# Neighbourhood attention block: when the spread softmax inverses are taken out of the shared PSUM bank, and the semaphores around that step

A Trainium2 kernel in raw Bass, reviewed for correctness before it was run.

## The reference

~~~python
import jax, jax.numpy as jnp
from jax import lax
import numpy as np
D_MODEL = 1024
BATCH = 1
SEQ = 1024
DEPTH = 2
GRID_W = 64
CTX_LEN = 256
N_MIXERS = 3
Q_BLOCK = 128
ROPE_THETA = 10000.0
NORM_EPS = 1e-6
GQA_HEAD_DIM = 128
GQA_HEADS = D_MODEL // GQA_HEAD_DIM
GQA_KV_HEADS = GQA_HEADS // 4
GQA_GROUP = GQA_HEADS // GQA_KV_HEADS
GQA_WIDTH = GQA_HEADS * GQA_HEAD_DIM
GQA_KV_WIDTH = GQA_KV_HEADS * GQA_HEAD_DIM
GQA_PROJ = 2 * GQA_WIDTH + 2 * GQA_KV_WIDTH
NA_HEAD_DIM = 64
NA_HEADS = D_MODEL // NA_HEAD_DIM
NA_WIDTH = NA_HEADS * NA_HEAD_DIM
NA_KH = 8
NA_KW = 16
NA_PROJ = 4 * NA_WIDTH
MLA_HEADS = 8
MLA_Q_LORA = 512
MLA_KV_LORA = 256
MLA_NOPE = 128
MLA_ROPE = 64
MLA_V = 128
MLA_WIDTH = MLA_HEADS * MLA_V
MLA_PROJ = MLA_Q_LORA + MLA_KV_LORA + MLA_ROPE + MLA_WIDTH
kernel_name = 'hybrid_gqa_natten_mla_prefix_dit'
def rms_norm(x, g):
    xf = x.astype(jnp.float32)
    y = xf * lax.rsqrt(jnp.mean(xf * xf, axis=-1, keepdims=True) + NORM_EPS)
    return (y * g.astype(jnp.float32)).astype(x.dtype)
def axial_rope_tables(n_tok, rot_dim):
    n_freq = rot_dim // 4
    inv = ROPE_THETA ** (-jnp.arange(n_freq, dtype=jnp.float32) / n_freq)
    t = jnp.arange(n_tok)
    row = (t // GRID_W).astype(jnp.float32)
    col = (t % GRID_W).astype(jnp.float32)
    ang_r = row[:, None] * inv
    ang_c = col[:, None] * inv
    ang = jnp.concatenate([ang_r, ang_r, ang_c, ang_c], axis=-1)
    return jnp.cos(ang), jnp.sin(ang)
def apply_axial_rope(x, cos, sin):
    n_freq = x.shape[-1] // 4
    bshape = (cos.shape[0],) + (1,) * (x.ndim - 3) + (cos.shape[1],)
    xs = x.reshape(x.shape[:-1] + (2, 2, n_freq))
    rot = jnp.concatenate([-xs[..., 1:2, :], xs[..., 0:1, :]], axis=-2).reshape(x.shape)
    return x * cos.reshape(bshape).astype(x.dtype) + rot * sin.reshape(bshape).astype(x.dtype)
def blocked_attention(q, k, v, scale):
    b, n_q = q.shape[:2]
    nb = n_q // Q_BLOCK
    qb = jnp.moveaxis(q.reshape((b, nb, Q_BLOCK) + q.shape[2:]), 1, 0)
    def one_block(q_blk):
        s = jnp.einsum('bqkgd,bnkd->bkgqn', q_blk, k, preferred_element_type=jnp.float32) * scale
        p = jax.nn.softmax(s, axis=-1).astype(v.dtype)
        return jnp.einsum('bkgqn,bnkd->bqkgd', p, v)
    o = lax.map(one_block, qb)
    return jnp.moveaxis(o, 0, 1).reshape((b, n_q) + o.shape[3:])
def gqa_axial_mixer(h_lat, h_ctx, w_in, q_g, k_g, w_out, cos, sin, need_ctx):
    def project(h):
        b, n = h.shape[:2]
        q, k, v, g = jnp.split(h @ w_in, [GQA_WIDTH, GQA_WIDTH + GQA_KV_WIDTH, GQA_WIDTH + 2 * GQA_KV_WIDTH], axis=-1)
        q = rms_norm(q.reshape(b, n, GQA_KV_HEADS, GQA_GROUP, GQA_HEAD_DIM), q_g)
        k = rms_norm(k.reshape(b, n, GQA_KV_HEADS, GQA_HEAD_DIM), k_g)
        v = v.reshape(b, n, GQA_KV_HEADS, GQA_HEAD_DIM)
        return q, k, v, g
    q_l, k_l, v_l, g_l = project(h_lat)
    q_c, k_c, v_c, g_c = project(h_ctx)
    q_l = apply_axial_rope(q_l, cos, sin)
    k_l = apply_axial_rope(k_l, cos, sin)
    scale = GQA_HEAD_DIM ** -0.5
    o_l = blocked_attention(q_l, jnp.concatenate([k_c, k_l], axis=1), jnp.concatenate([v_c, v_l], axis=1), scale)
    y_l = (o_l.reshape(h_lat.shape[:2] + (GQA_WIDTH,)) * jax.nn.silu(g_l)) @ w_out
    if not need_ctx:
        return y_l, None
    o_c = blocked_attention(q_c, k_c, v_c, scale)
    y_c = (o_c.reshape(h_ctx.shape[:2] + (GQA_WIDTH,)) * jax.nn.silu(g_c)) @ w_out
    return y_l, y_c
def neighbourhood_mixer(h_lat, h_ctx, w_in, rpb, w_out, need_ctx):
    b, n = h_lat.shape[:2]
    rows = n // GRID_W
    kh = min(NA_KH, rows)
    kw = NA_KW
    def project(h):
        q, k, v, g = jnp.split(h @ w_in, [NA_WIDTH, 2 * NA_WIDTH, 3 * NA_WIDTH], axis=-1)
        sh = h.shape[:2] + (NA_HEADS, NA_HEAD_DIM)
        return q.reshape(sh), k.reshape(sh), v.reshape(sh), g
    q_l, k_l, v_l, g_l = project(h_lat)
    q_c, k_c, v_c, g_c = project(h_ctx)
    grid = (b, rows, GRID_W, NA_HEADS, NA_HEAD_DIM)
    qg, kg, vg = q_l.reshape(grid), k_l.reshape(grid), v_l.reshape(grid)
    scale = NA_HEAD_DIM ** -0.5
    row_start = jnp.clip(jnp.arange(rows) - kh // 2, 0, rows - kh)
    col_idx = jnp.clip(jnp.arange(GRID_W) - kw // 2, 0, GRID_W - kw)[:, None] + jnp.arange(kw)
    col_off = col_idx - jnp.arange(GRID_W)[:, None] + (NA_KW - 1)
    def row_block(r):
        rs = row_start[r]
        q_r = lax.dynamic_index_in_dim(qg, r, axis=1, keepdims=False)
        k_win = lax.dynamic_slice_in_dim(kg, rs, kh, axis=1)[:, :, col_idx]
        v_win = lax.dynamic_slice_in_dim(vg, rs, kh, axis=1)[:, :, col_idx]
        row_off = rs + jnp.arange(kh) - r + (NA_KH - 1)
        bias = rpb[:, row_off[None, :, None], col_off[:, None, :]]
        s_loc = jnp.einsum('bqhd,biqjhd->bhqij', q_r, k_win, preferred_element_type=jnp.float32) * scale + bias
        s_ctx = jnp.einsum('bqhd,bchd->bhqc', q_r, k_c, preferred_element_type=jnp.float32) * scale
        s = jnp.concatenate([s_loc.reshape(b, NA_HEADS, GRID_W, kh * kw), s_ctx], axis=-1)
        p = jax.nn.softmax(s, axis=-1).astype(v_l.dtype)
        p_loc = p[..., :kh * kw].reshape(b, NA_HEADS, GRID_W, kh, kw)
        p_ctx = p[..., kh * kw:]
        return jnp.einsum('bhqij,biqjhd->bqhd', p_loc, v_win) + jnp.einsum('bhqc,bchd->bqhd', p_ctx, v_c)
    o = lax.map(row_block, jnp.arange(rows))
    o = jnp.moveaxis(o, 0, 1).reshape(b, n, NA_WIDTH)
    y_l = (o * jax.nn.silu(g_l)) @ w_out
    if not need_ctx:
        return y_l, None
    o_c = blocked_attention(q_c[:, :, :, None, :], k_c, v_c, scale)
    y_c = (o_c.reshape(h_ctx.shape[:2] + (NA_WIDTH,)) * jax.nn.silu(g_c)) @ w_out
    return y_l, y_c
def mla_mixer(h_lat, h_ctx, w_in, q_g, kv_g, w_uq, w_ukv, w_out, cos, sin, need_ctx):
    def project(h, use_rope):
        b, n = h.shape[:2]
        c_q, c_kv, k_r, g = jnp.split(h @ w_in, [MLA_Q_LORA, MLA_Q_LORA + MLA_KV_LORA, MLA_Q_LORA + MLA_KV_LORA + MLA_ROPE], axis=-1)
        q = (rms_norm(c_q, q_g) @ w_uq).reshape(b, n, MLA_HEADS, MLA_NOPE + MLA_ROPE)
        kv = (rms_norm(c_kv, kv_g) @ w_ukv).reshape(b, n, MLA_HEADS, MLA_NOPE + MLA_V)
        q_nope, q_rope = q[..., :MLA_NOPE], q[..., MLA_NOPE:]
        k_nope, v = kv[..., :MLA_NOPE], kv[..., MLA_NOPE:]
        k_r = k_r[:, :, None, :]
        if use_rope:
            q_rope = apply_axial_rope(q_rope, cos, sin)
            k_r = apply_axial_rope(k_r, cos, sin)
        q = jnp.concatenate([q_nope, q_rope], axis=-1)
        k = jnp.concatenate([k_nope, jnp.broadcast_to(k_r, (b, n, MLA_HEADS, MLA_ROPE))], axis=-1)
        return q, k, v, g
    q_l, k_l, v_l, g_l = project(h_lat, True)
    q_c, k_c, v_c, g_c = project(h_ctx, False)
    scale = (MLA_NOPE + MLA_ROPE) ** -0.5
    o_l = blocked_attention(q_l[:, :, :, None, :], jnp.concatenate([k_c, k_l], axis=1), jnp.concatenate([v_c, v_l], axis=1), scale)
    y_l = (o_l.reshape(h_lat.shape[:2] + (MLA_WIDTH,)) * jax.nn.silu(g_l)) @ w_out
    if not need_ctx:
        return y_l, None
    o_c = blocked_attention(q_c[:, :, :, None, :], k_c, v_c, scale)
    y_c = (o_c.reshape(h_ctx.shape[:2] + (MLA_WIDTH,)) * jax.nn.silu(g_c)) @ w_out
    return y_l, y_c
def setup_inputs(seed: int = 0) -> dict:
    key = jax.random.key(seed)
    ks = jax.random.split(key, 24)
    f32 = jnp.float32
    D = D_MODEL
    n_a = len(range(0, DEPTH, N_MIXERS))
    n_b = len(range(1, DEPTH, N_MIXERS))
    n_c = len(range(2, DEPTH, N_MIXERS))
    def dense(k, shape):
        return jax.random.normal(k, shape, f32) * shape[-2] ** -0.5
    def gain(k, shape):
        return 1.0 + 0.05 * jax.random.normal(k, shape, f32)
    return {
        'x': jax.random.normal(ks[0], (BATCH, SEQ, D), f32),
        'c': jax.random.normal(ks[1], (BATCH, D), f32),
        'ctx': jax.random.normal(ks[2], (BATCH, CTX_LEN, D), f32),
        'c_ctx': jax.random.normal(ks[3], (D,), f32),
        'mod_w': 0.5 * dense(ks[4], (DEPTH, D, 3 * D)),
        'mod_b': 0.01 * jax.random.normal(ks[5], (DEPTH, 3 * D), f32),
        'norm_g': gain(ks[6], (DEPTH, D)),
        'final_g': gain(ks[7], (D,)),
        'ga_w_in': dense(ks[8], (n_a, D, GQA_PROJ)),
        'ga_q_g': gain(ks[9], (n_a, GQA_HEAD_DIM)),
        'ga_k_g': gain(ks[10], (n_a, GQA_HEAD_DIM)),
        'ga_w_out': dense(ks[11], (n_a, GQA_WIDTH, D)),
        'na_w_in': dense(ks[12], (n_b, D, NA_PROJ)),
        'na_rpb': 0.1 * jax.random.normal(ks[13], (n_b, NA_HEADS, 2 * NA_KH - 1, 2 * NA_KW - 1), f32),
        'na_w_out': dense(ks[14], (n_b, NA_WIDTH, D)),
        'mla_w_in': dense(ks[15], (n_c, D, MLA_PROJ)),
        'mla_q_g': gain(ks[16], (n_c, MLA_Q_LORA)),
        'mla_kv_g': gain(ks[17], (n_c, MLA_KV_LORA)),
        'mla_w_uq': dense(ks[18], (n_c, MLA_Q_LORA, MLA_HEADS * (MLA_NOPE + MLA_ROPE))),
        'mla_w_ukv': dense(ks[19], (n_c, MLA_KV_LORA, MLA_HEADS * (MLA_NOPE + MLA_V))),
        'mla_w_out': dense(ks[20], (n_c, MLA_WIDTH, D)),
    }
def reference(x, c, ctx, c_ctx, mod_w, mod_b, norm_g, final_g,
              ga_w_in, ga_q_g, ga_k_g, ga_w_out,
              na_w_in, na_rpb, na_w_out,
              mla_w_in, mla_q_g, mla_kv_g, mla_w_uq, mla_w_ukv, mla_w_out):
    n_lat = x.shape[1]
    cos_a, sin_a = axial_rope_tables(n_lat, GQA_HEAD_DIM)
    cos_m, sin_m = axial_rope_tables(n_lat, MLA_ROPE)
    xc = ctx
    for i in range(DEPTH):
        kind, j = i % N_MIXERS, i // N_MIXERS
        need_ctx = i < DEPTH - 1
        shift, scale, gate = jnp.split(jax.nn.silu(c) @ mod_w[i] + mod_b[i], 3, axis=-1)
        shift_c, scale_c, gate_c = jnp.split(jax.nn.silu(c_ctx) @ mod_w[i] + mod_b[i], 3, axis=-1)
        h = rms_norm(x, norm_g[i]) * (1.0 + scale[:, None]) + shift[:, None]
        hc = rms_norm(xc, norm_g[i]) * (1.0 + scale_c) + shift_c
        if kind == 0:
            y, yc = gqa_axial_mixer(h, hc, ga_w_in[j], ga_q_g[j], ga_k_g[j], ga_w_out[j], cos_a, sin_a, need_ctx)
        elif kind == 1:
            y, yc = neighbourhood_mixer(h, hc, na_w_in[j], na_rpb[j], na_w_out[j], need_ctx)
        else:
            y, yc = mla_mixer(h, hc, mla_w_in[j], mla_q_g[j], mla_kv_g[j], mla_w_uq[j], mla_w_ukv[j], mla_w_out[j], cos_m, sin_m, need_ctx)
        x = x + gate[:, None] * y
        if need_ctx:
            xc = xc + gate_c * yc
    return rms_norm(x, final_g)
_drawn_inputs = setup_inputs
def setup_inputs(seed=0):
    import zlib
    import numpy as np
    out = dict(_drawn_inputs(seed))
    spreads = {}
    factors = {'ctx': 3.382, 'mod_b': 8.0, 'norm_g': 8.0, 'ga_q_g': 8.0, 'ga_k_g': 8.0, 'na_rpb': 8.0}
    for name, (base, spread) in spreads.items():
        noise = np.random.default_rng([zlib.crc32(name.encode()), seed]).standard_normal(out[name].shape)
        drawn = base * np.exp(spread * noise) if base else spread * noise
        out[name] = __import__('jax').numpy.asarray(drawn.astype(out[name].dtype))
    for name, factor in factors.items():
        out[name] = (out[name] * factor).astype(out[name].dtype)
    return out
~~~

## The kernel before

This version failed with a data race:

~~~text
PsumBankConflict: PSUM bank conflict (core 0): Activation READ(nO) and the earlier PE WRITE(nO) both use PSUM bank 5, partitions 0-31, and nothing orders them: the earlier instruction is PE instruction #7034 and engine Activation is only synchronized with PE instructions through #7028. Two engines may not access one 2048-byte PSUM bank within the same 32-partition quadrant at the same time, reads included and whether or not their bytes overlap (here partitions 0-127 on PE and 0-127 on Activation): the bank is one single-ported RAM per partition and the hardware does not arbitrate. On trn2 the NEFF runs to completion and NRT reports TRAINIUM_NC_ERROR_TYPE_PSUM_COLLISION (NRT_EXEC_COMPLETED_WITH_ERR, code 1004), a colliding read can return corrupted data and a colliding Activation or DVE write is mostly dropped; measured for every pairing of a PE write, an Activation read or write and a DVE read or write in one block, clean across quadrants and across banks. Order the two with a semaphore wait, or put them on different banks. (neuron-cc's scheduler fences such pairs, in a pass concourse does not run; Tile serializes the accesses to each PSUM bank.)
Prior Instruction I-15078 :  PE Matmult out=[dt.float32@nO_set+640:[[1024, 128], [1, 128]]] in=[dt.float32r@npt_lo_14409_set+2432:[[3072, 128], [1, 128]], dt.float32r@v_strip_14407_set+896:[[3072, 128], [1, 128]]] start_tensor_calc=False stop_tensor_calc=True tile_size=(128, 128) tile_position=(0, 0)  update:S[n_pv]++1
[cut]
~~~

Parts that the change does not touch are left out, as marked.

~~~python
from contextlib import ExitStack, contextmanager
import numpy as np
import concourse.bass as bass
from concourse import mybir
ALU = mybir.AluOpType
ACT = mybir.ActivationFunctionType
F32 = mybir.dt.float32
F32R = mybir.dt.float32r
I32 = mybir.dt.int32
AX = mybir.AxisListType.X
P = 128
D = 1024
KT = D // P
NCTX, NLAT = 256, 1024
T = NCTX + NLAT
TT = T // P
CT = NCTX // P
GRID_W = 64
EPS = 1e-6
THETA = 10000.0
HD = 128
QH, KVH = 8, 2
GROUP = QH // KVH
NH, ND = 16, 64
KH, KW = 8, 16
ROWS = NLAT // GRID_W
MASKED = -1e30
SEED = 1.8352579e-20
BIAS_ROWS, BIAS_W = 2 * KH - 1, 2 * GRID_W - 1
STRIPS, HALVES = 4, 2
STRIP_W, KEY_W = GRID_W // STRIPS, 2 * KW
STRIP_KEYS = ROWS * KEY_W
KEY_ROWS = 12
LOCAL = KEY_ROWS * KEY_W
NKEYS = LOCAL + NCTX
KINDS = 3
KIND = (0, 1, 1, 2)
FIRST_COL = (0, 8, 24, 32)
PAIRS = NH // 2
UNITS = STRIPS * PAIRS
STEPS = 4 * UNITS
ALL_CHUNKS = [(0, NCTX), (NCTX, 512), (NCTX + 512, 512)]
LAT_CHUNKS = [(NCTX, 512), (NCTX + 512, 512)]
# ... lines 44 to 57 left out
AREA_H = (0, 80)
AREA_X = (80, 120)
AREA_MID = (120, 160)
AREA_W = (160, 199)
AREA_QKV = (80, 160)
AREA_SCRATCH = (120, 140)
AREA_TABLES = (184, 200)
AREA_STAGE = (184, 199)
AREA_CONST = (203.5, 207)
class Core:
    BASE = 17 * 1024
# ... lines 69 to 81 left out
    def ps(self, name, shape):
        return self.stack.enter_context(self.nc.psum_tensor(name, shape, F32))
    def sem(self, name):
        self.sems.append(self.nc.alloc_semaphore(name=name))
        return self.sems[-1]
    @contextmanager
    def block(self):
# ... lines 89 to 95 left out
        for sem in old:
            self.nc.release_semaphore(sem)
# ... lines 98 to 112 left out
class NormSteps:
    PARTS = [(0, NCTX, 1), (NCTX, NLAT, 0)]
# ... lines 115 to 125 left out
    def reciprocals(self, dve):
        dve.wait_ge(self.rooted, 1)
        dve.reciprocal(self.inv[:, :], self.root[:, :]).then_inc(self.recd, 1)
    def spread_inverses(self, pe):
        pe.wait_ge(self.recd, 1)
# ... lines 131 to 176 left out
class SideVectors:
# ... lines 178 to 191 left out
    def product(self, pe, g):
# ... lines 193 to 200 left out
        last.then_inc(self.mm, 1)
    def take_row(self, eng, u, copy):
        eng.wait_ge(self.mm, 2 * u + 2)
        if u >= len(self.row):
            eng.wait_ge(self.turned, u + 1 - len(self.row))
        copy(self.row[u % len(self.row)][:, :], self.banks[u % len(self.banks)][:, :]).then_inc(self.rows, 1)
    def turn(self, pe, u):
        pe.wait_ge(self.rows, u + 1)
# ... lines 209 to 286 left out
def norm_and_first_projections(c, io, consts, xt, hi, lo, mod, cols, first, wbuf, qk, kd, khi, klo, vhi, vlo, inv, q_split, w):
# ... lines 288 to 290 left out
    NQK, N = QH + KVH, QH + KVH + KT
    G0, V0 = (QH + KVH + KVH) * HD, (QH + KVH) * HD
    RING = 6
    with c.scope(AREA_SCRATCH):
# ... lines 295 to 321 left out
        BESIDE = len(beside.halves)
# ... lines 323 to 329 left out
        GROUPS = (2, 0, 1)
# ... lines 331 to 348 left out
        with c.block() as block:
# ... lines 350 to 514 left out
            def _(act):
                def high(n):
                    act.wait_ge(loaded, 16 * (n // 2))
                    half = slice((n % 2) * P, (n % 2 + 1) * P)
                    act.copy(whi[:, :, half], raw[:, :, half]).then_inc(w_hi, 1)
                def take(m):
                    bank = 3 * (m % 2)
# ... lines 522 to 536 left out
                def key_high(h):
                    act.wait_ge(done, QH + h + 1)
                    act.copy(khi[:, h, :], kd[:, h, :]).then_inc(khd, 1)
                act.wait_ge(s_vec, 16 * 6)
                act.activation(vec[0:16, :], vec[0:16, :], ACT.Silu).then_inc(silu, 1)
                for t in range(TT):
                    act.wait_ge(turned_x, 2 * t + 1)
                    act.copy(xt[:, 0:4, t * P:(t + 1) * P],
                             tps[:, 0, :].rearrange("p (k q) -> p k q", k=4)).then_inc(taken[0], 1)
                    if t:
# ... lines 547 to 553 left out
                for n in range(N):
# ... lines 555 to 561 left out
                    if n == NQK - 1:
                        act.wait_ge(summed, NQK)
                        act.copy(rows[0:64, :], sums[0:64, :]).then_inc(rows_out, 1)
                        act.copy(rows[64:96, 0:NCTX], sums[64:96, 0:NCTX]).then_inc(rows_out, 1)
                        act.wait_ge(turned, 1)
                        spots = rb[:, :].rearrange("p (b g) -> p b g", b=4)
                        act.activation(inv[:, :, CT:].rearrange("p m (g b) -> p b g m", g=2),
                                       spots[:, :, 0:64].rearrange("p b (g m) -> p b g m", g=2)[:, :, :, 0:NQK],
                                       ACT.Sqrt, bias=consts["eps"][:, :], scale=1.0 / HD)
                        act.activation(inv[:, :, 0:CT].rearrange("p m b -> p b m"), spots[:, 0:CT, 64:64 + NQK],
                                       ACT.Sqrt, bias=consts["eps"][:, :], scale=1.0 / HD).then_inc(rooted, 1)
                    if n == N - 2:
                        act.wait_ge(loaded, 16 * (N // 2))
                        act.wait_ge(cosd, NQK)
                        act.wait_ge(sind, NQK)
                        act.copy(vwhi[:, :, :], raw[:, :, :]).then_inc(vw_hi, 1)
                act.wait_ge(beside.turned, BESIDE)
                key_high(0)
                key_high(1)
                act.wait_ge(vw_lo, 1)
                act.wait_ge(done, 1)
                act.copy(q_split[0][:, NCTX:NCTX + 512], qk[:, 0, NCTX:NCTX + 512]).then_inc(q0h, 1)
                for t in range(TT):
                    act.wait_ge(vmm, t + 1)
                    act.copy(vhi[:, t, :], ps[:, t % RING, 0:256]).then_inc(v_hi, 1)
            @block.vector
            def _(dve):
# ... lines 589 to 636 left out
                for n in range(N):
# ... lines 638 to 643 left out
                    if n == NQK:
                        dve.wait_ge(rooted, 1)
                        dve.reciprocal(inv[:, :, :], inv[:, :, :]).then_inc(recd, 1)
                    if 1 <= n <= QH:
                        rotate(n - 1)
# ... lines 649 to 692 left out
BIAS_FILLS = sum(len(bias_gaps(f, r)) for f in range(HALVES) for r in range(8))
# ... lines 694 to 714 left out
GQA_TILES = [(NCTX + P * j, T) for j in range(NLAT // P)] + [(P * j, NCTX) for j in range(CT)]
GQA_N = len(GQA_TILES)
GQA_GROUPS = GQA_N // 2
S_RING = 5
# ... lines 719 to 721 left out
CHUNKS_BEFORE = [sum(len(key_chunks(q)) for q in range(p)) for p in range(GQA_N + 1)]
CHUNKS = CHUNKS_BEFORE[-1]
# ... lines 724 to 740 left out
def grouped_attention(c, io, consts, qk, khi, klo, vhi, vlo, inv_qk, q_split, wa, w_out):
# ... lines 742 to 746 left out
    with c.scope(AREA_H, (170, 171)):
# ... lines 748 to 753 left out
        g = c.sb("gate_in", [P, T])
        inv = c.sb("inv_sums", [P, 256])
        mx, sums = c.sb("mx", [P, 5, 3]), c.sb("sums", [P, GQA_N, 3])
        top = c.sb("mx_raw", [P, 5])
        nm, tot, rec = c.sb("nm", [P, 5]), c.sb("tot", [P, GQA_N]), c.sb("rec", [P, GQA_N])
        S, TB, O = c.ps("S", [P, S_RING, 512]), c.ps("TB", [P, 2, 512]), c.ps("O", [P, 512])
        q_hi, q_lo = c.sem("gq_hi"), c.sem("gq_lo")
        qkd, mxd, nmd, expd = c.sem("g_scores"), c.sem("g_max"), c.sem("g_negmax"), c.sem("g_exp")
        topd = c.sem("g_max_raw")
        totd, recd, gated, invd = c.sem("g_total"), c.sem("g_recip"), c.sem("g_gated"), c.sem("g_inv")
        td, hid, lod = c.sem("g_turned"), c.sem("g_pt_hi"), c.sem("g_pt_lo")
        pvd, od, gl = c.sem("g_pv"), c.sem("g_out"), c.sem("g_gate_in")
        filled, spaced, tabled = c.sem("bias_filled"), c.sem("bias_spaced"), c.sem("bias_tabled")
        def pt(p):
# ... lines 768 to 780 left out
        LAG = 3
        PRODUCT = 2 + LAG
        OUT = PRODUCT + 2
        TAIL = OUT - 1
# ... lines 785 to 789 left out
        with c.block() as block:
# ... lines 791 to 811 left out
            def _(pe):
# ... lines 813 to 832 left out
                def product(h, kv, gr, second, k):
# ... lines 834 to 838 left out
                    if 0 in blocks:
                        at_least(pe, lod, CHUNKS, h, chunk_no(2 * gr + 1, len(key_chunks(q)) - 1))
                        at_least(pe, recd, GQA_GROUPS, h, gr)
                        at_least(pe, od, GQA_GROUPS, h, gr - 1)
                        for s in range(2):
                            pe.transpose(O[:, 256 + s * P:256 + (s + 1) * P],
# ... lines 845 to 847 left out
                    for t in blocks:
# ... lines 849 to 852 left out
                        if t == n - 1:
                            last.then_inc(pvd, 1)
                def body(h, kv, kvp, tail=False):
                    prev = kvp is not None
# ... lines 857 to 869 left out
            def _(dve):
# ... lines 871 to 896 left out
                def out(h, gr):
                    head = h - 1 if gr < 0 else h
                    tok = GQA_TILES[(2 * gr) % GQA_N][0]
                    at_least(dve, pvd, GQA_GROUPS, h, gr)
                    dve.tensor_copy(inv[:, :], O[:, 256:512]).then_inc(invd, 1)
                    at_least(dve, invd, GQA_GROUPS, h, gr)
                    dve.tensor_tensor(qk[:, bass.ds(head, 1), tok:tok + 256].rearrange("p a n -> p (a n)"),
                                      O[:, 0:256], inv[:, :], ALU.mult).then_inc(od, 1)
                def body(h, kv, kvp, tail=False):
                    prev = kvp is not None
# ... lines 907 to 925 left out
            def _(act):
                def q_high(h, piece, no, user, users_head):
                    a, n = piece
                    at_least(act, qkd, CHUNKS, users_head, user)
                    act.copy(qhi[:, a:a + n], qk[:, bass.ds(h, 1), a:a + n].rearrange("p a n -> p (a n)")).then_inc(q_hi, 1)
                def exps(h, p, k):
                    a, n = key_chunks(p)[k]
# ... lines 933 to 939 left out
                def high(h, p, k):
# ... lines 941 to 943 left out
                    if k == 0:
                        at_least(act, pvd, GQA_GROUPS, h, pt_user_before(p))
                    hi, _ = pt(p)
                    act.copy(hi[:, a // P:(a + n) // P, :],
                             TB[:, no % 2, 0:n].rearrange("p (b q) -> p b q", q=P)).then_inc(hid, 1)
                def body(h, kv, kvp, tail=False):
# ... lines 950 to 969 left out
            def _(pool):
# ... lines 971 to 975 left out
                def gate(h, gr):
# ... lines 977 to 979 left out
                    at_least(pool, gl, 1, 16 * head, 15)
                    at_least(pool, od, GQA_GROUPS, h, gr)
                    pool.tensor_tensor(o, o, g[:, tok:tok + 256], ALU.mult).then_inc(gated, 1)
                def body(h, kv, kvp, tail=False):
# ... lines 984 to 1003 left out
PSUM_BANKS = 8
PAIRS2 = [(kind, 2 * i) for i in range(KT // 2) for kind in "qg"] + [("k", 2 * i) for i in range(KT // 2)]
DIRECT = 2
# ... lines 1007 to 1012 left out
NOPS = OP0[NP2]
OP_OF = [(j, r, name) for j in range(NP2) for r, name in enumerate(pair_ops(j))]
SLOTS = 5
# ... lines 1016 to 1024 left out
ITEM_DMAS = [{"q": 4, "k": 4, "g": 1}[kind] for kind, _ in PAIRS2 for _ in range(4 if kind == "k" else 2)]
# ... lines 1026 to 1031 left out
def out_and_second_projections(c, io, consts, mod, qk, hi, lo, wa, w1, keys, bias0, w_out, w, w_out1):
    nc = c.nc
    ORDER = [*range(CT, TT), *range(CT)]
    N = TT
# ... lines 1036 to 1044 left out
    with c.scope((203, 203.5)):
        ss, root, inv = c.sb("x1_sums", [P, N]), c.sb("x1_root", [P, N]), c.sb("x1_inv", [P, N])
    with c.scope((120, 152)):
        wb_hi, wb_lo = c.sb("w_out_hi_b", [P, 4, D], F32R), c.sb("w_out_lo_b", [P, 4, D], F32R)
# ... lines 1049 to 1086 left out
    with c.scope():
# ... lines 1088 to 1130 left out
        PLACE = (0, 2, 1)
# ... lines 1132 to 1139 left out
        MOVING = {"A11": (part_of_h(hi, 0, 0), part_of_h(lo, 0, 0)), "A12": (part_of_h(hi, 1, 0), part_of_h(lo, 1, 0)),
                  "S4": (part_of_h(hi, 1, 1), part_of_h(lo, 1, 1)), "A22": (t4_hi, t4_lo), "S1": (t1_hi, t1_lo),
                  "S2": (t2_hi, t2_lo), "S3": (t3_hi, t3_lo)}
        BANK_RING = (0, 1, 3, 4, 5, 2)
# ... lines 1144 to 1151 left out
        VB = D // 256
        V_RING = (2, 0, 1, 6, 3, 7)
# ... lines 1154 to 1168 left out
        with c.block() as block:
# ... lines 1170 to 1458 left out
            def _(act):
                def o_high(n):
                    if n >= 2:
                        act.wait_ge(mm, n - 1)
                    act.copy(o_hi[:, n % 2, :, :], qk[:, :, tokens(n)]).then_inc(ohd, 1)
                def w_high(k):
                    act.wait_ge(wl[k], 16)
                    act.copy(wb_hi[:, k, :], wb_raw[:, k, :]).then_inc(whd, 1)
                def gate_row(s):
                    act.wait_ge(gt, s + 1)
                    if s:
                        act.wait_ge(td, N - CT)
                    act.copy(gate[:, :], ps[:, 6:8, :].rearrange("p a n -> p (a n)")).then_inc(gd, 1)
                def norm(n):
                    act.wait_ge(x1d, n + 1)
# ... lines 1474 to 1477 left out
                    act.wait_ge(rcd, n + 1)
                    act.activation(work(n), x_tile(n), ACT.Copy, scale=inv[:, n:n + 1]).then_inc(xnd, 1)
                def scale(n):
                    s = 1 if ORDER[n] < CT else 0
# ... lines 1482 to 1500 left out
                def cast(o):
# ... lines 1502 to 1509 left out
                    else:
                        act.wait_ge(summed, combos_before(o) + 1)
                        from_ = wsum[:, o % SLOTS, :, :]
                    act.copy(whi[:, o % SLOTS, :, :], from_).then_inc(w2h, 1)
                def keep(j):
                    act.wait_ge(mm2, OP0[j] + 1)
                    if j > DIRECT:
                        consumed(act, j - 1, 0, 0)
                    act.copy(part1[:, :], bank(j, 0)).then_inc(kept, 1)
                def high(j, i, f):
                    kind = PAIRS2[j][0]
# ... lines 1521 to 1534 left out
                    else:
                        for s in range(STRIPS):
                            last = act.copy(stage[:, PLACE[slot], 256 * s:256 * s + 256].rearrange("p (r w) -> p r w", w=KEY_W),
                                            strip_keys(from_, s))
                        last.then_inc(outh, 1)
                def high_ctx(j, i):
                    n = 2 * keys_before(j) + i
                    act.wait_ge(mm2, OP0[j] + (4 if i == 0 else 8))
                    if n:
                        act.wait_ge(cst, 64 * n)
                    act.copy(cstage[:, 0, :], ps[:, 6 + i, 0:NCTX]).then_inc(cth, 1)
                def v_high(i):
                    act.wait_ge(vld[i % 2], 16 * (i // 2 + 1))
                    if i == 0:
                        act.wait_ge(mm2, OP0[NP2 - 1] + 3)
                    if i > 1:
                        act.wait_ge(vmm, (i - 1) * TT)
                    act.copy(v_buffers(i)[1][:, :, :], v_buffers(i)[0][:, :, :]).then_inc(vh, 1)
                act.wait_ge(t1s, 3)
                act.copy(t1_hi[:, :, :], t1_raw[:, :, :]).then_inc(t1h, 1)
                for j, r, name in OP_OF:
                    o, t, kind = OP0[j] + r, j - DIRECT, PAIRS2[j][0]
# ... lines 1557 to 1579 left out
                    if o == 2:
                        act.wait_ge(t2s, 2)
                        act.copy(t2_hi[:, :, :], t2_raw[:, :, :]).then_inc(t2h, 1)
                    if o == 4:
                        act.wait_ge(t4s, 2)
                        act.copy(t4_hi[:, :, :], t4_raw[:, :, :]).then_inc(t4h, 1)
                    if o == 7:
                        act.wait_ge(t3s, 2)
                        act.copy(t3_hi, t3_raw).then_inc(t3h, 1)
                high(NP2 - 1, 0, 1)
                high_ctx(NP2 - 1, 1)
                high(NP2 - 1, 1, 0)
                for u in range(VB * TT):
# ... lines 1593 to 1595 left out
                    if u == 3:
                        act.wait_ge(g1t, 1)
                        act.copy(gate1[:, :], ps[:, 4:6, :].rearrange("p a n -> p (a n)")).then_inc(g1d, 1)
                    act.wait_ge(vmm, u + 1)
                    if u >= 3:
                        act.wait_ge(vst[u % 3], v_stored_by(u))
                    act.copy(vstage[:, u % 3, :].rearrange("p (a y z) -> p a y z", a=2, y=4)[:, :, 0:4:3, :],
                             ps[:, V_RING[u % len(V_RING)], 0:256].rearrange("p (a y z) -> p a y z", a=2, y=2)).then_inc(voh, 1)
            @block.vector
            def _(dve):
# ... lines 1606 to 1623 left out
                def reciprocal(n):
                    dve.wait_ge(rtd, n + 1)
                    dve.reciprocal(inv[:, n:n + 1], root[:, n:n + 1]).then_inc(rcd, 1)
                def low(n):
                    dve.wait_ge(hid, n + 1)
# ... lines 1629 to 1848 left out
KQ = 2 * STRIP_KEYS + 4 * 256
KQ_IN = 2 * STRIP_KEYS + 2 * 256
def neighbourhood_and_out(c, io, consts, keys, bias0, w_hi, w_lo):
    nc = c.nc
    with c.scope((0, 80), (112, 134.5)):
        kc = keys[:, 0:NH * NCTX].rearrange("p (h n) -> p h n", h=NH)
        kq = keys[:, NH * NCTX:].rearrange("p (s n) -> p s n", s=2)
        with c.place((112, 134.5)):
            g, both0 = c.sb("gate_in1", [P, 2, 256]), c.sb("n_rec_both0", [P, HALVES, 2, 64])
            bias = [bias0, *(c.sb(f"bias_set{i}", [P, HALVES, NKEYS]) for i in (1, 2))]
            prob = c.sb("nprob", [P, 3, NKEYS])
            inv, o = (c.sb(f"n_{x}", [P, 256]) for x in ("inv", "o"))
        with c.place((205.5, 207)):
            both = [both0, c.sb("n_rec_both1", [P, HALVES, 2, 64])]
        vs = c.sb("v_strip", [P, 2, 6, 256], F32R)
        pthi, ptlo = c.sb("npt_hi", [P, 2, 12, P], F32R), c.sb("npt_lo", [P, 2, 12, P], F32R)
        ohi, olo = c.sb("on_hi", [P, 2, PAIRS, 256], F32R), c.sb("on_lo", [P, 2, PAIRS, 256], F32R)
        half = consts["silu_pad"][:, :, :].rearrange("p k n -> p (k n)")
        x, work, gain = c.sb("x_strip", [P, D]), c.sb("x_work", [P, D]), c.sb("final_gain", [P, D])
        nm, sums, rec, ss, mean, rinv, newton = (consts["selector"][:, 8 * i:8 * i + 8] for i in range(7))
    with c.scope():
        S, TB = c.ps("nS", [P, 2, 512]), c.ps("nTB", [P, 2, 512])
        O, acc = c.ps("nO", [P, 2, 512]), c.ps("nacc", [P, 2, 512])
        turnd = c.sem("q_swapped")
        gl, zero = c.sem("gain_in"), c.sem("bias_zeroed")
        qkl, vl = [c.sem(f"qk_in{i}") for i in range(2)], [c.sem(f"v_in{i}") for i in range(2)]
        bl = [c.sem(f"bias_in{i}") for i in range(3)]
        qkd, mxd, expd, recd, td, hid, lod = (c.sem(x_) for x_ in (
            "n_scores", "n_max", "n_exp", "n_recip", "n_turned", "n_pt_hi", "n_pt_lo"))
        pvd, halfd, invd, sumd, gid, od, ohd, old = (c.sem(x_) for x_ in (
            "n_pv", "n_half", "n_inv", "n_summed", "n_gate_inv", "n_gated", "n_o_hi", "n_o_lo"))
        om, xl, x2d, sqd, rtd, rcd, outd, st = (c.sem(x_) for x_ in (
            "l_mm", "x1_in", "x2_half", "x2_squared", "x2_seeded", "x2_newton", "x_out", "x_stored"))
        meand, rootd, late, switched = c.sem("x2_mean"), c.sem("x2_root_done"), c.sem("x2_late_root"), c.sem("root_table_in")
        lated, repd, invt = c.sem("x2_late_recip"), c.sem("n_rec_spread"), c.sem("n_inv_turned")
        x_last, st_last = [c.sem(f"x1_last_in{b}") for b in range(2)], [c.sem(f"x_last_stored{b}") for b in range(2)]
        LAG = 2
        PV = LAG + 3
        OUT = PV + 1
        INV = PV + 2
        O1 = 4
        TILES = STRIPS * HALVES
        LATE = TILES - 3
        SETS = 3
        def S_(a, n):
            return S[:, :, :].rearrange("p b n -> p (b n)")[:, a:a + n]
        def place(p):
            u = p // 4
            return u // PAIRS, u % PAIRS, (p // 2) % 2, p % 2, u % 2
        def key_pieces(p):
            _, i, a, f, slot = place(p)
            own = NH * NCTX + KQ * slot + STRIP_KEYS * a + P * f
            return [(512 - NCTX, NCTX, keys[:, NCTX * (2 * i + a):NCTX * (2 * i + a) + NCTX]),
                    (512, LOCAL, keys[:, own:own + LOCAL])]
        def turns(f, k):
            return [(0, 2, 8 + f), (2, 3, 3 * f)][k]
        def rows(a):
            return slice(64 * a, 64 * a + 64)
        def o_step(p):
            n = p - O1 - 32
            if not 0 <= n < 32 * STRIPS:
# ... lines 1910 to 1917 left out
        END = STEPS + 32 + O1 + 4
        with c.block() as block:
            @block.sync
            def _(sp):
# ... lines 1922 to 1931 left out
                def vg_in(u):
                    s, i, slot = u // PAIRS, u % PAIRS, u % 2
                    if u >= 2:
                        sp.wait_ge(pvd, 2 * (u - 2) + 2)
                    for r in range(4):
                        sp.dma_start(vs[KEY_W * r:KEY_W * r + KEY_W, slot, 0:4, :].bitcast(F32),
# ... lines 1938 to 1944 left out
                bias_in(1)
                for u in range(UNITS):
                    if u + 1 < UNITS:
                        kq_in(u + 1)
                        bias_in(2 * u + 2)
                    vg_in(u)
                    if u + 1 < UNITS:
                        bias_in(2 * u + 3)
                    if u == PAIRS + 2:
                        sp.dma_start(gain[:, :], io["final_g"].rearrange("(a d) -> a d", a=1).broadcast_to([P, D])).then_inc(gl, 16)
            @block.tensor
            def _(pe):
# ... lines 1957 to 1964 left out
                    q1, q2 = kq[:, slot, at:at + P], kq[:, slot, at + 512:at + 512 + P]
                    for at, n, moving in key_pieces(p):
                        pe.matmul(S_(at, n), q1, moving, start=True, stop=False)
                        last = pe.matmul(S_(at, n), q2, moving, start=False, stop=True)
                    last.then_inc(qkd, 1)
                def turn(p, k):
                    _, _, _, f, _ = place(p)
                    b0, n, _ = turns(f, k)
                    if k == 0:
                        pe.wait_ge(expd, p + 1)
                    if p:
                        pe.wait_ge(lod, 2 * (p - 1) + k + 1)
                    for b in range(n):
                        last = pe.transpose(TB[:, k, b * P:(b + 1) * P], prob[:, p % 3, (b0 + b) * P:(b0 + b + 1) * P],
                                            consts["ident"][:, :])
                    last.then_inc(td, 1)
                def spread_inverses(u):
                    pe.wait_ge(repd, 2 * u + 2)
                    if u:
                        pe.wait_ge(invd, u)
                    for f in range(HALVES):
                        last = pe.transpose(O[:, 1, 256 + f * P:256 + (f + 1) * P],
                                            both[u % 2][:, f, :, :].rearrange("p a n -> p (a n)"), consts["ident"][:, :])
                    last.then_inc(invt, 1)
                def product(gr, second):
                    _, _, a, _, slot = place(2 * gr)
                    hi, lo = (t[:, gr % 2, :, :].rearrange("p j q -> p (j q)") for t in (pthi, ptlo))
                    to = O[:, gr % 2, 0:256]
                    if not second:
                        if gr >= 2:
                            pe.wait_ge(sumd, gr - 1)
                        if a == 1:
                            spread_inverses(gr // 2)
                        pe.wait_ge(lod, 4 * gr + 4)
                        if gr % 2 == 0:
                            pe.wait_ge(vl[slot], 96 * (gr // 4 + 1))
                    work_ = [[(4, 4, 0, 256), (5, 5, 0, 256), (1, 1, 0, 256)],
                             [(2, 2, 0, 256), (0, 0, 0, P), (3, 3, P, P)]][second]
                    for n, (j, v, at, width) in enumerate(work_):
                        stat = vs[:, slot, v, a * P:(a + 1) * P]
                        first, final = not second and n == 0, second and n == 2
                        pe.matmul(to[:, at:at + width], stat, hi[:, 256 * j + at:256 * j + at + width], start=first, stop=False)
                        last = pe.matmul(to[:, at:at + width], stat, lo[:, 256 * j + at:256 * j + at + width], start=False, stop=final)
                    if second:
                        last.then_inc(pvd, 1)
                def out_project(tile, b, k):
                    s, f = tile // 2, tile % 2
# ... lines 2012 to 2021 left out
                for p in range(END):
# ... lines 2023 to 2025 left out
                    if 0 <= q < STEPS:
                        turn(q, 0)
                        turn(q, 1)
                    gr = (p - PV + 1) // 2
                    if 0 <= gr < STEPS // 2:
                        product(gr, (p - PV + 1) % 2 == 1)
                    if o_step(p):
                        out_project(*o_step(p))
            @block.scalar
            def _(act):
                def exps(p):
                    act.wait_ge(mxd, p + 1)
                    pr = prob[:, p % 3, :]
                    act.activation(pr, pr, ACT.Exp, scale=-1.0, bias=nm[:, p % 4:p % 4 + 1],
                                   accum_out=sums[:, p % 8:p % 8 + 1]).then_inc(expd, 1)
                def high(p, k):
                    _, _, _, f, _ = place(p)
                    _, n, j = turns(f, k)
                    act.wait_ge(td, 2 * p + k + 1)
                    if k == 0 and f == 0 and p // 2 >= 2:
                        act.wait_ge(pvd, p // 2 - 1)
                    act.copy(pthi[:, p // 2 % 2, j:j + 2 * n - 1:2, :],
                             TB[:, k, 0:n * P].rearrange("p (b q) -> p b q", q=P)).then_inc(hid, 1)
                def fold(gr):
                    _, _, a, _, _ = place(2 * gr)
                    act.wait_ge(pvd, gr + 1)
                    if gr >= 2:
                        act.wait_ge(od, gr // 2)
                    act.copy(half[rows(a), :], O[rows(1 - a), gr % 2, 0:256]).then_inc(halfd, 1)
                def take_inverses(u):
                    act.wait_ge(invt, u + 1)
                    if u:
                        act.wait_ge(od, u)
                    act.copy(inv[:, :], O[:, 1, 256:512]).then_inc(invd, 1)
                def norm(tile):
                    act.wait_ge(x2d, 2 * tile + 2)
                    if tile:
                        act.wait_ge(st, 16 * tile)
                    act.activation(work[:, :], x_of(tile), ACT.Square, scale=D ** -0.5,
                                   accum_out=ss[:, tile:tile + 1]).then_inc(sqd, 1)
                    if tile >= LATE:
                        act.wait_ge(sqd, tile + 1)
                        act.activation(mean[:, tile:tile + 1], ss[:, tile:tile + 1], ACT.Sqrt,
                                       bias=consts["eps"][:, :]).then_inc(late, 1)
                def x_in(tile):
                    if tile >= TILES - 2:
                        act.wait_ge(mxd, STEPS - 4 + 2 * (tile - TILES + 2))
                    act.dma_start(x_of(tile), tile_rows(io["x1"], tile)).then_inc(
                        xl if tile < TILES - 2 else x_last[tile - TILES + 2], 16)
                def x_out(tile):
                    if tile < TILES - 1:
                        act.wait_ge(outd, 2 * tile + 2)
                        act.dma_start(tile_rows(io["out"][0], tile), work[:, :]).then_inc(st, 16)
                        return
                    for b in range(2):
                        act.wait_ge(outd, 2 * tile + b + 1)
                        act.dma_start(tile_rows(io["out"][0], tile)[:, :, 512 * b:512 * b + 512],
                                      work[:, 512 * b:512 * b + 512]).then_inc(st_last[b], 16)
                for p in range(END):
                    q = p - LAG
                    if p == 4 * PAIRS + 2:
                        x_in(0)
                    if 0 <= p - 1 < STEPS:
                        exps(p - 1)
                    if 0 <= q < STEPS:
                        high(q, 0)
                        high(q, 1)
                    if p >= OUT and (p - OUT) % 2 == 0 and (p - OUT) // 2 < STEPS // 2:
                        fold((p - OUT) // 2)
                    if p >= INV and (p - INV) % 4 == 0 and (p - INV) // 4 < UNITS:
                        take_inverses((p - INV) // 4)
                    done = o_step(p - 2)
                    if done and done[1] == 1 and done[2] == PAIRS - 1:
                        norm(done[0])
                    for later in (4, 6):
                        done = o_step(p - later)
                        if not (done and done[1] == 1 and done[2] == PAIRS - 1 and (later == 4) == (done[0] >= LATE)):
                            continue
                        x_out(done[0])
                        if done[0] + 1 < TILES - 2:
                            x_in(done[0] + 1)
                    if p == STEPS + 1:
                        act.activation(mean[:, TILES - 1:TILES], consts["eps"][:, :], ACT.Sqrt).then_inc(switched, 1)
                        act.wait_ge(switched, 1)
                    if p in (STEPS - 2, STEPS):
                        x_in(TILES - 2 + (p - STEPS + 2) // 2)
                act.wait_ge(st, 16 * (TILES - 1))
                for b in range(2):
                    act.wait_ge(st_last[b], 16)
            @block.vector
            def _(dve):
                def biggest(p):
# ... lines 2118 to 2130 left out
                def reciprocal(p):
                    dve.wait_ge(expd, p + 1)
                    if p >= 8:
                        dve.wait_ge(repd, p // 2 - 3)
                    dve.reciprocal(rec[:, p % 8:p % 8 + 1], sums[:, p % 8:p % 8 + 1]).then_inc(recd, 1)
                def low(p, k):
# ... lines 2137 to 2162 left out
                def finish(tile):
                    if tile < LATE:
                        dve.wait_ge(rootd, tile + 1)
                    else:
                        dve.wait_ge(late, tile - LATE + 1)
                        dve.reciprocal(rinv[:, tile:tile + 1], mean[:, tile:tile + 1]).then_inc(lated, 1)
                        dve.wait_ge(lated, tile - LATE + 1)
                    for b in range(2):
                        cols = slice(512 * b, 512 * b + 512)
# ... lines 2172 to 2199 left out
            def _(pool):
# ... lines 2201 to 2212 left out
                        pool.wait_ge(rcd, at + 2)
                        pool.tensor_scalar(t, t, -0.5, 1.5, op0=ALU.mult, op1=ALU.add).then_inc(rcd, 1)
                        pool.wait_ge(rcd, at + 3)
                        pool.tensor_tensor(y, y, t, ALU.mult).then_inc(rootd if n == 2 else rcd, 1)
                def swap(u):
                    if u >= UNITS:
                        return
                    slot = u % 2
                    pool.wait_ge(qkl[slot], 16 * (u // 2 + 1))
                    for x in range(2):
                        pool.tensor_copy(kq[64 * x:64 * x + 64, slot, KQ_IN:],
                                         kq[64 - 64 * x:128 - 64 * x, slot, 2 * STRIP_KEYS:KQ_IN]).then_inc(turnd, 1)
                        pool.wait_ge(turnd, 2 * (u - 1) + x + 1)
                pool.wait_ge(zero, SETS - 1)
                swap(1)
                def replicate(gr):
                    if gr >= 2 * UNITS:
                        return
                    u, a = gr // 2, gr % 2
                    pool.wait_ge(recd, 2 * gr + 2)
                    if u >= 2:
                        pool.wait_ge(invt, u - 1)
                    at = 2 * gr % 8
                    pool.tensor_copy(both[u % 2][:, :, a, :],
                                     rec[:, at:at + 2].unsqueeze(2).broadcast_to([P, HALVES, 64])).then_inc(repd, 1)
                    pool.wait_ge(repd, gr + 1)
                replicate(0)
                replicate(1)
                for u in range(UNITS):
                    s, i, slot = u // PAIRS, u % PAIRS, u % 2
                    if u:
                        pool.wait_ge(old, u)
                    swap(u + 2)
                    if u >= 12 and u % 4 == 0:
                        root(u // 4 - 3)
                    replicate(2 * u + 2)
                    pool.wait_ge(invd, u + 1)
                    pool.wait_ge(vl[slot], 96 * (u // 2 + 1))
                    pool.tensor_tensor(inv[:, :], inv[:, :], g[:, u % 2, :], ALU.mult).then_inc(gid, 1)
                    pool.wait_ge(gid, u + 1)
                    replicate(2 * u + 3)
                    pool.wait_ge(sumd, 2 * u + 2)
                    pool.tensor_tensor(o[:, :], half[:, :], inv[:, :], ALU.mult).then_inc(od, 1)
                    pool.wait_ge(od, u + 1)
                    if s >= 2:
                        pool.wait_ge(om, 32 * (s - 2) + 32)
# ... lines 2259 to 2263 left out
def backbone(nc, io, stop=None):
    with ExitStack() as stack:
        c = Core(nc, stack)
        with c.scope(AREA_CONST):
# ... lines 2268 to 2270 left out
            mod, cols = c.sb("mod", [P, 2, 24, 2]), c.sb("cols", [P, 66])
            inv = c.sb("qk_inv", [P, QH + KVH, TT])
        def scratch(name, shape):
            return nc.dram_tensor(name, shape, F32).ap()
# ... lines 2275 to 2307 left out
        steps = [
            lambda: norm_and_first_projections(c, io, consts, xt, hi, lo, mod, cols, FirstWeights(c, "q0", ga, 0, wbuf),
                                               wbuf, qk, kd, khi, klo, vhi, vlo, inv, q_split, ga),
            lambda: grouped_attention(c, io, consts, qk, khi, klo, vhi, vlo, inv, q_split, wa, ga_out),
            lambda: out_and_second_projections(c, io, consts, mod, qk, hi, lo, wa, w1, keys, bias0, ga_out, na, na_out),
            lambda: neighbourhood_and_out(c, io, consts, keys, bias0, *w1),
# ... lines 2314 to 2316 left out
_INS = ['x', 'c', 'ctx', 'c_ctx', 'mod_w', 'mod_b', 'norm_g', 'final_g', 'ga_w_in', 'ga_q_g', 'ga_k_g', 'ga_w_out',
        'na_w_in', 'na_w_out']
def kernel(**inputs):
# ... lines 2320 to 2331 left out
    for name, a in arrays.items():
# ... lines 2333 to 2335 left out
        io[name] = nc.dram_tensor(f"in_{name}", a.shape, _mybir.dt.from_np(a.dtype), kind="ExternalInput").ap()
    io["out"] = nc.dram_tensor("out", (1, NLAT, D), F32, kind="ExternalOutput").ap()
# ... lines 2338 to 2341 left out
~~~

## The change

The transposed softmax reciprocals share PSUM bank 1 of `O` with the odd product group of each unit. The change stops reading them on a semaphore of their own. ScalarE now copies them inside `fold`, once the whole odd product has finished and `pvd` has been raised. The semaphore `invt` and the step constant `INV` go away, and GpSimd's reuse of the `both` buffers is tied to `pvd` instead.

~~~diff
--- before.py
+++ after.py
@@ -1879,14 +1879,13 @@
             "n_pv", "n_half", "n_inv", "n_summed", "n_gate_inv", "n_gated", "n_o_hi", "n_o_lo"))
         om, xl, x2d, sqd, rtd, rcd, outd, st = (c.sem(x_) for x_ in (
             "l_mm", "x1_in", "x2_half", "x2_squared", "x2_seeded", "x2_newton", "x_out", "x_stored"))
         meand, rootd, late, switched = c.sem("x2_mean"), c.sem("x2_root_done"), c.sem("x2_late_root"), c.sem("root_table_in")
-        lated, repd, invt = c.sem("x2_late_recip"), c.sem("n_rec_spread"), c.sem("n_inv_turned")
+        lated, repd = c.sem("x2_late_recip"), c.sem("n_rec_spread")
         x_last, st_last = [c.sem(f"x1_last_in{b}") for b in range(2)], [c.sem(f"x_last_stored{b}") for b in range(2)]
         LAG = 2
         PV = LAG + 3
         OUT = PV + 1
-        INV = PV + 2
         O1 = 4
         TILES = STRIPS * HALVES
         LATE = TILES - 3
         SETS = 3
@@ -1982,11 +1981,10 @@
                     pe.wait_ge(repd, 2 * u + 2)
                     if u:
                         pe.wait_ge(invd, u)
                     for f in range(HALVES):
-                        last = pe.transpose(O[:, 1, 256 + f * P:256 + (f + 1) * P],
+                        pe.transpose(O[:, 1, 256 + f * P:256 + (f + 1) * P],
                                             both[u % 2][:, f, :, :].rearrange("p a n -> p (a n)"), consts["ident"][:, :])
-                    last.then_inc(invt, 1)
                 def product(gr, second):
                     _, _, a, _, slot = place(2 * gr)
                     hi, lo = (t[:, gr % 2, :, :].rearrange("p j q -> p (j q)") for t in (pthi, ptlo))
                     to = O[:, gr % 2, 0:256]
@@ -2050,14 +2048,11 @@
                     _, _, a, _, _ = place(2 * gr)
                     act.wait_ge(pvd, gr + 1)
                     if gr >= 2:
                         act.wait_ge(od, gr // 2)
+                    if a == 1:
+                        act.copy(inv[:, :], O[:, 1, 256:512]).then_inc(invd, 1)
                     act.copy(half[rows(a), :], O[rows(1 - a), gr % 2, 0:256]).then_inc(halfd, 1)
-                def take_inverses(u):
-                    act.wait_ge(invt, u + 1)
-                    if u:
-                        act.wait_ge(od, u)
-                    act.copy(inv[:, :], O[:, 1, 256:512]).then_inc(invd, 1)
                 def norm(tile):
                     act.wait_ge(x2d, 2 * tile + 2)
                     if tile:
                         act.wait_ge(st, 16 * tile)
@@ -2091,10 +2086,8 @@
                         high(q, 0)
                         high(q, 1)
                     if p >= OUT and (p - OUT) % 2 == 0 and (p - OUT) // 2 < STEPS // 2:
                         fold((p - OUT) // 2)
-                    if p >= INV and (p - INV) % 4 == 0 and (p - INV) // 4 < UNITS:
-                        take_inverses((p - INV) // 4)
                     done = o_step(p - 2)
                     if done and done[1] == 1 and done[2] == PAIRS - 1:
                         norm(done[0])
                     for later in (4, 6):
@@ -2230,9 +2223,9 @@
                         return
                     u, a = gr // 2, gr % 2
                     pool.wait_ge(recd, 2 * gr + 2)
                     if u >= 2:
-                        pool.wait_ge(invt, u - 1)
+                        pool.wait_ge(pvd, 2 * u - 2)
                     at = 2 * gr % 8
                     pool.tensor_copy(both[u % 2][:, :, a, :],
                                      rec[:, at:at + 2].unsqueeze(2).broadcast_to([P, HALVES, 64])).then_inc(repd, 1)
                     pool.wait_ge(repd, gr + 1)
~~~

## The check

The check is the build for the chip, then a run in the instruction-level simulator with its race detector on. The run must end, and the outputs must be finite and agree with the reference within bounds. The ways it can end:

A. it passes
B. a data race: two accesses to the same memory (SBUF, PSUM or DRAM) that nothing orders, a PSUM bank conflict among them
C. a semaphore race: a wait that different increments can meet, or an increment or clear that is not ordered with a wait and can change what the wait sees
D. deadlock or hang: instructions wait on each other for ever, whether the build finds the cycle, the simulator stops, or the run times out
E. NaN or inf turns up in an output or on the way
F. wrong values: finite, but they differ from the reference by more than the check allows
G. a read of memory that was never written or still holds another tile's data, or an access out of bounds
H. the build refuses the kernel: no space, an operand or instruction that the hardware rules do not allow, or a check of the builder such as low-precision accumulation
I. the chip stops the program with an error

## The review, before the run

Numbering: unit u has groups gr = 2u + a, and group gr uses bank `gr % 2` = a. Bank 1 therefore holds the odd product in columns 0:256 and the spread inverses in 256:512.

**Bank 1 of `O`, the place that failed.**
- PE writes it only inside `product(2u+1)`: two transposes, six matmuls, then six more on the next trip. The last of these raises `pvd` to 2u+2.
- ACT now reads columns 256:512 after `act.wait_ge(pvd, gr + 1)`, which is 2u+2. PE runs in order, so this covers the transposes, which no longer carry an increment.
- PE returns to bank 1 in `product(2u+3, False)`. Its first line there is `pe.wait_ge(sumd, gr - 1)`, again 2u+2, ahead of `spread_inverses`.
- The sum step (its DVE code is not shown) needs `halfd`, raised by the ACT copy that follows the inverse copy. `invd >= u+1` orders the same pair again.
- DVE's read of bank 1 for group 2u+1 must follow `halfd`, so it comes after both ACT reads.
- The reported ACT/PE pair is now ordered on every unit.

**Data in 256:512 after `start=True`.** The product's first matmul clears the written bits of the whole bank. The Trainium skill's PSUM page says that only bits are cleared and data stays readable. `grouped_attention` does the same: transposes to `O[:, 256:…]`, products in `O[:, 0:256]`, and a copy after `pvd`.

**`inv`.** ACT writes it, GpSimd scales it in place (`gid`) and reads it for `od`. The rewrite for unit u sits after `act.wait_ge(od, gr // 2)` with gr = 2u+1, so od >= u. Unit 0 has no earlier reader. The removed `od` wait is fully replaced.

**`both[u % 2]`.** The last reader is `spread_inverses(u-2)` in group 2u-3, whose completion makes `pvd` 2u-2. The new wait is `pool.wait_ge(pvd, 2 * u - 2)`, which is exact. Read-after-write is still `repd >= 2u+2`.

**Orderings lost.** ACT no longer waits on `invt` at trip 4u+7. `high` has its own `pvd` wait, and `fold(2u)` at trip 4u+6 has already waited od >= u. No visible line relied on the removed edge.

**Deadlock.**
- `invd` = u+1 now needs `pvd` = 2u+2, from PE trip 4u+7. ACT takes it at trip 4u+8.
- That product needs `repd >= 2u+2`. The second of those comes from `replicate(2u+1)` in GpSimd iteration u-1, behind `invd >= u`, which ACT raises at trip 4u+4.
- `replicate(2u+3)` moves later. It is needed by PE trip 4u+10 and by `reciprocal(4u+14)`, both beyond ACT trip 4u+8. Its `recd >= 4u+8` depends on `exps(4u+7)`, issued earlier in ACT trip 4u+8.
- `fold(2u+2)` at trip 4u+10 waits od >= u+1. That already needed `sumd >= 2u+2`, hence `fold(2u+1)`, so the later `invd` adds no cycle.
- On the last unit, `fold(63)` runs at trip 132, below END = 168. It brings `invd` to 32, which matches the last GpSimd wait. `replicate(64)` and `replicate(65)` return at once.

**Semaphores.** `invd` is raised by ACT alone, once per unit, and `pvd` by PE alone, once per group. No wait can be met by mixed increments. No visible use of `invt` or `INV` remains.

**Layout.** `both` is [query, f, a, 64]. Its transposes give partition 64a+n and column 128f+q, which matches `half[rows(a)]` and the product columns. The rec index `2 * gr % 8` plus f equals p % 8.

**Least trust.** The earlier run stopped around the first inverse read, so the remaining trips of this block have not been shown to run. That covers the DVE ordering of sum, reciprocal and low in lines not shown, the output projection, and `both1` at (205.5, 207) inside the constant area. That placement looks meant to reuse dead `mod`, `cols` and `qk_inv` storage, but the offsets are not visible.

Chances: A 0.77, B 0.08, C 0.02, D 0.05, E 0.01, F 0.03, G 0.01, H 0.02, I 0.01.

Forecast: A.

## The result

The version passed the check. It also gave the right result on a Trainium2 chip.

## Why

**The failing pair, identified.** The old report names a PE write to `nO_set+640` as the earlier access. `O` is [P, 2, 512], so 640 is bank 1, column 128. The operands are `npt_lo` + 2432 = 1536 + 256·3 + 128 and `v_strip` + 896 = 256·3 + 128. That is the `lo` matmul of `(3, 3, P, P)` with a = 1 and slot 0, the last matmul of an odd group and the one that carries `n_pv`.

**Why nothing ordered it before.** `take_inverses(u)` ran at ACT trip INV + 4u = 4u+7. On PE trip 4u+7, `(p - PV + 1) // 2` is 2u+1 and the remainder is 1, so PE issues the second half of that same bank's product. The wait on `invt` covered only the transposes, issued one trip earlier.

ACT had also waited for `td` of that trip's turns. The second half is three entries with two matmuls each, six in all, which fits the gap from #7028 to #7034. The two accesses used different columns of one bank, and the report says such a conflict does not depend on shared bytes.

**What orders it now.** The inverse copy sits in `fold` below `act.wait_ge(pvd, gr + 1)`. For gr = 2u+1 that is 2u+2, reached only when the last matmul of the odd group completes. The transposes come earlier in PE's stream, so they need no increment of their own. At trip 4u+8 the `td` waits in `high` already come from transposes that PE issues after the odd product, except on the last unit, which has no turns left at trip 132. There, with a wait of `gr`, or with the copy placed above the wait, nothing shown would keep ACT out while the odd product is still writing (not run).

**PE's next write to bank 1.** `product(2u+3, False)` first waits `sumd >= 2u+2`, and `spread_inverses(u+1)` then waits `invd >= u+1`. The second wait names the inverse copy directly.

**Order of the two copies.** The inverse copy precedes the copy that raises `halfd`. With the two exchanged, `halfd` could release another engine's read of bank 1 while ACT still reads the inverses. The reader of `halfd` is in omitted lines, so this stays a likely failure (not run).

**Inverses surviving the product.** The group's first matmul has `start=True` after the transposes have filled columns 256:512. The Trainium skill's PSUM page says such a matmul clears written bits over the bank and leaves data in place. The matching output agrees with this.

**`inv` and `both`.** The dropped `od` wait of `take_inverses` is replaced by `act.wait_ge(od, gr // 2)`, which is od >= u for gr = 2u+1; `fold(2u)` has already waited for the same value.

The new `pool.wait_ge(pvd, 2 * u - 2)` is exact. It is also implied: `replicate(2u+2)` waits pvd >= 2u, and GpSimd has already waited `invd >= u` in the iteration before, which `fold(2u-1)` raises only after pvd >= 2u.

**No cycle.** `invd` now comes from ACT trip 4u+8 and needs `product(2u+1)`, on PE trips 4u+6 and 4u+7. That product needs `repd >= 2u+2`, whose last increment comes from GpSimd iteration u-1 behind `invd >= u`, raised at ACT trip 4u+4. Each need points to an earlier trip, and the run ended.

**Not settled.** The first run stopped at one fault, so whether other faults stood behind it in the old version is unknown. No run separates the parts of the change, and no run shows the cost of the later `invd`.

## On a chip

A simulator pass by itself leaves open how real PSUM treats the inverses when the product's first matmul clears the bank's written bits; the Trainium skill's PSUM page reports that only bits are cleared. Here the chip run gave the right result, but nothing shown gives its speed.

## The review in hindsight

The forecast of a pass was right. The deciding step was "ACT now reads columns 256:512 after `act.wait_ge(pvd, gr + 1)`, which is 2u+2", joined with the remark that PE runs in order, so the transposes need no increment. The review then closed the other direction with `sumd` and `invd`, and worked out the deadlock by trips.

One claim was given without argument: "The earlier run stopped around the first inverse read". The printed operands fix slot 0, which means some even unit; unit 0 is likely, since the same pair is unordered there too. The claim only fed the paragraph on least trust.

The review called the new `pvd` wait "exact" but did not notice that GpSimd's earlier wait on `invd` already implies it, so a number too low would have been covered by that wait, though one too high could still hang. It also did not decode the report's addresses, which, with the printed update of `n_pv`, would have confirmed directly that the write was the last matmul of an odd group.

## What to carry to other kernels

When two kinds of data share one PSUM bank, the reader must be ordered against every access that another engine makes to the bank in its 32-partition quadrants, not only against the write that made its own columns: each such access must either end before the read starts or wait for the read. When a semaphore is removed, list every wait that stood beside it and show, with numbers, which remaining wait replaces each one. In a conflict report, decode the operand offsets into buffer, slot and group to find which write the reader's wait failed to cover.
